# A change to a kernel

A Trainium2 kernel in raw Bass. Each change is traced through the code before it is run; then its result is given, and at the end why.

## The inputs

From the reference program:

~~~python
D_MODEL = 1024
BATCH = 1
SEQ = 256
DEPTH = 1
SB_HEADS = 8
SB_HEAD_DIM = 64
MLA_HEADS = 8
QK_NOPE_DIM = 64
QK_ROPE_DIM = 32
V_HEAD_DIM = 64
Q_LORA_RANK = 256
KV_LORA_RANK = 128
SB_WIDTH = SB_HEADS * SB_HEAD_DIM
MLA_WIDTH = MLA_HEADS * V_HEAD_DIM
D_MIX = SB_WIDTH + MLA_WIDTH
IN_COLS = 3 * SB_WIDTH + Q_LORA_RANK + KV_LORA_RANK + QK_ROPE_DIM
D_FF = 2816
CONV_WIDTH = 3
PLE_DIM = 256
Q_BLOCK = 128
ROPE_THETA = 10000.0
NORM_EPS = 1e-6
MAX_POS_OFFSET = 4096
MEM_LEN = 256
HEAD_DIM = 64
NSA_HEADS = 8
NSA_GROUPS = 2
NSA_HPG = NSA_HEADS // NSA_GROUPS
NSA_WIDTH = NSA_HEADS * HEAD_DIM
KV_WIDTH = NSA_GROUPS * HEAD_DIM
CMP_BLOCK = 32
CMP_STRIDE = 16
CMP_HIDDEN = 256
SLC_BLOCK = 64
SLC_TOPK = 16
WINDOW = 512
NSA_Q_BLOCK = 64
FORCE = 1e6
CONV_WIDTH_2 = 512
CONV_KSIZE = 31
MEM_HEADS = 4
MEM_HEAD_DIM = 128
MEM_WIDTH = MEM_HEADS * MEM_HEAD_DIM
N_BRANCH = 3
D_FF_2 = -(-8 * D_MODEL // (3 * 256)) * 256
RMS_EPS = 1e-6
LN_EPS = 1e-5
def setup_inputs(seed=0):
    out = dict(first_inputs(seed))
    for name, value in second_inputs(seed + 1).items():
        if name != "x":
            out[name + "_2"] = value
    return out
def setup_inputs(seed=0):
    import zlib
    import numpy as np
    out = dict(_drawn_inputs(seed))
    spreads = {}
    factors = {'conv_b': 7.264,
     'g_ple_gate': 5.782,
     'b_ple_gate': 8.0,
     'norm_mix_2': 8.0,
     'nsa_qk_norm_2': 8.0,
     'cmp_pos_2': 23.732,
     'conv_b_2': 42.63,
     'conv_ln_g_2': 36.495,
     'conv_ln_b_2': 64.0,
     'norm_mem_2': 8.0,
     'mem_qk_norm_2': 8.0,
     'norm_ffn_2': 6.423}
    for name, (base, spread) in spreads.items():
        noise = np.random.default_rng([zlib.crc32(name.encode()), seed]).standard_normal(out[name].shape)
        drawn = base * np.exp(spread * noise) if base else spread * noise
        out[name] = __import__('jax').numpy.asarray(drawn.astype(out[name].dtype))
    for name, factor in factors.items():
        out[name] = (out[name] * factor).astype(out[name].dtype)
    return out
~~~

## The kernel

This version passes the check below. Parts that the changes do not touch are left out, as marked.

~~~python
import math
from contextlib import ExitStack
import numpy as np
import concourse.bass as bass
from concourse import mybir
F32 = mybir.dt.float32
F32R = mybir.dt.float32r
BF16 = mybir.dt.bfloat16
I32 = mybir.dt.int32
ALU = mybir.AluOpType
ACT = mybir.ActivationFunctionType
AX = mybir.AxisListType
P = 128
S = 256
D = 1024
DC = D // P
QT = S // P
HEADS = 8
DH = 64
ROPE = 32
FF = 2816
FC = FF // P
KSIZE = 31
MEMH = 4
CMP = 15
CSTEP = 16
EPS = 1e-6
LN_EPS = 1e-5
NEG = -1e30
BPT = 8
TILE = BPT * P
NRAW = 5
NSPLIT = 6
NBANK = 3
STAGES = [
# ... lines 36 to 44 left out
FIRST = {}
KC = {}
# ... lines 47 to 50 left out
NTILES = _b // BPT
assert _b % BPT == 0
OUTER = 16
UPS = [("qup", 0), ("qup", 1), ("kup", 0), ("qup", 2), ("qup", 3), ("kup", 1), ("qup", 4), ("qup", 5), ("kup", 2),
       ("qup", 6), ("qup", 7), ("kup", 3)]
DOWN_AFTER = {1: 0, 2: 1, 3: 2, 4: 3, 6: 4, 7: 5, 9: 6, 10: 7}
TAIL = [(range(4), range(OUTER, FC - 2)), (range(4), range(FC - 2, FC)), (range(4, 8), range(OUTER, FC))]
def ffn_order(up, down):
    order = []
    for q in range(FC // 2):
        order += range(FIRST[up] + 32 * q, FIRST[up] + 32 * q + 32)
        if q in DOWN_AFTER:
            c = 2 * DOWN_AFTER[q]
            order += [FIRST[down] + m * FC + k for m in range(8) for k in (c, c + 1)]
    return order + [FIRST[down] + m * FC + k for ms, ks in TAIL for m in ms for k in ks]
ORDER = []
# ... lines 67 to 80 left out
POS = {b: i for i, b in enumerate(ORDER)}
assert sorted(ORDER) == list(range(NTILES * BPT))
def runs(n):
    out = []
    for i, b in enumerate(ORDER[n * BPT:(n + 1) * BPT]):
        t, at = divmod(b, BPT)
        if out and out[-1][1] == t and out[-1][2] + out[-1][3] == at and out[-1][0] + out[-1][3] == i:
            out[-1][3] += 1
        else:
            out.append([i, t, at, 1])
    return out
RUNS = [runs(n) for n in range(NTILES)]
LANDED = []
for _n in range(NTILES):
    LANDED.append((LANDED[_n - NRAW] if _n >= NRAW else 0) + 16 * len(RUNS[_n]))
FFN_TILES = {POS[FIRST[u] + i] // BPT for u in ("up", "up2") for i in range(16 * FC)}
FFN_TILES |= {POS[FIRST[u] + i] // BPT for u in ("down", "down2") for i in range(8 * FC)}
def lo_on_vector(n):
    return n % 3 == 2 if n not in FFN_TILES else n % 3 != 0
# ... lines 100 to 103 left out
FILL = {
# ... lines 105 to 110 left out
AFTER = {9: ("ln", "norm"), 10: ("ln", "silu")}
FILL_TURNED = [("brconv", 2)]
FILL_OUT = [("brconv", 3), ("brconv", 4), ("brconv", 5)]
FILL_SPLIT = [("brconv", 6), ("brconv", 7)]
# ... lines 115 to 138 left out
OUTS = outputs()
OUT = {o: i for i, o in enumerate(OUTS)}
TM = {n for n, _, _, o in STAGES if o == "tm"}
BLOCKS = {n: k * m for n, k, m, _ in STAGES}
def last_block(o):
    name, m = o
    if name == "stat" or (name in TM and m == 0):
        return None
    if name in TM:
        return POS[FIRST[name] + BLOCKS[name] - 1]
    if name.removesuffix("g") in ("brmem", "brconv"):
        return POS[FIRST[name.removesuffix("g")] + 12 * m + (7 if name.endswith("g") else 11)]
    return POS[FIRST[name] + (m + 1) * KC[name] - 1]
# ... lines 152 to 157 left out
PLAIN_STATS = ("gk", "gv", "kcT", "vc", "lnmean")
FFN_OUTS = {(n, m) for n in ("up", "up2") for m in range(2 * FC)} | {("stat", "memk0"), ("stat", "memk1")}
BANK, PREV, FREE_COUNT = {}, {}, {}
# ... lines 161 to 178 left out
S_USES = ([("sb", u) for u in range(4)] + [("mla", u) for u in range(8)] + [("mem", u) for u in range(2)]
          + [("cmp", u) for u in range(2)] + [("slc", u) for u in range(4)] + [("win", u) for u in range(4)])
T_USES = [("cum", u) for u in range(4)] + [("osb", 0)] + [("mla", u) for u in range(8)] + [("omla", 0)]
T_USES += [("mem", 0), ("mem", 1), ("omem", 0)]
T_USES += [("cmp", u) for u in range(2)] + [("slc", u) for u in range(4)] + [("win", u) for u in range(4)]
T_USES += [("onsa", 0)]
O_USES = [u for u in S_USES]
T_COUNT, _c = {}, 0
for _u in T_USES:
    if _u[0] not in ("cum", "osb", "omla", "omem", "onsa"):
        _c += 1
        T_COUNT[_u] = _c
SU = {u: i for i, u in enumerate(S_USES)}
TU = {u: i for i, u in enumerate(T_USES)}
OU = {u: i for i, u in enumerate(O_USES)}
UNITS = [u for u in S_USES if u[0] != "sb"]
UI = {u: i for i, u in enumerate(UNITS)}
UNITS2 = UNITS[8:]
CONSTS = [
    ("g_pre_mix", 8), ("g_q_lat", 2), ("g_kv_lat", 1), ("g_grp_sb", 4), ("g_grp_mla", 4), ("g_post_mix", 8),
    ("g_pre_ffn", 8), ("conv_w", 3 * 2 * FC), ("conv_b", 2 * FC), ("g_post_ffn", 8), ("g_ple_gate", 8),
    ("b_ple_gate", 8), ("g_post_ple", 8), ("norm_mix_2", 8), ("nsa_qk_norm_2", 4), ("cmp_pos_2", 32),
    ("conv_w_2", 4 * KSIZE), ("conv_b_2", 4), ("conv_ln_g_2", 4), ("conv_ln_b_2", 4), ("norm_mem_2", 8),
    ("mem_qk_norm_2", 2), ("norm_ffn_2", 8), ("freq", 1), ("sign", 1),
]
COL, _c = {}, 0
for _n, _w in CONSTS:
    COL[_n] = _c
    _c += _w
NCONST = _c
MEMK_AT = {2: 0, 4: 1}
MEM_SCALE = P ** -0.5
BIAS_STEP = 6
MID_STEP = 4
EARLY_TAPS = 44
def bases(pairs):
    out, c = {}, 0
    for name, n in pairs:
        out[name] = c
        c += n
    return out
NORMS = [("h1", 8), ("qlat", 2), ("kvlat", 1), ("mem", 8), ("postmix", 8),
         ("preffn", 8), ("memk0", 1), ("memk1", 1), ("postffn", 8), ("plegate", 8), ("postple", 8), ("mix2", 8), ("ks", 2), ("kw", 2),
         ("q0", 2), ("q1", 2), ("qm0", 2), ("qm1", 2), ("kc", 1), ("lnvar", 4), ("ffn2", 8)]
SQ0 = bases(NORMS)
RT_ORDER = ["h1", "qlat", "kvlat", "mem", "osb", "omla", "postmix", "preffn", "memk0", "memk1", "postffn", "plegate",
            "postple", "mix2", "ks", "kw", "q0", "q1", "qm0", "qm1", "kc", "lnvar", "ffn2"]
RT = {n: i for i, n in enumerate(RT_ORDER)}
TN0 = bases([("h1", 4), ("ql", 1), ("kvl", 1), ("mem", 4), ("xn2", 4)])
SPLITS = [("h1", 8), ("ql", 2), ("kvl", 1), ("mem", 8), ("o", 8), ("ffn", 8), ("a", FC), ("p", 2), ("ph", 8),
          ("xn2", 8), ("bk", 1), ("bv", 1), ("om", 4), ("cv", 4), ("on", 4), ("y", 8), ("hf", 8), ("a2", FC)]
SP0 = bases(SPLITS)
X0 = bases([("postmix", 4), ("postffn", 4), ("postple", 4), ("wout", 8), ("final", 8)])
O_SPLIT = {"osb": SP0["o"], "omla": SP0["o"] + 4, "omem": SP0["om"], "onsa": SP0["on"]}
def program(nc, stream, xT, memT, pT, pos, consts, w2, out):
    ctx = ExitStack()
    with ctx:
        def sb(name, shape, dt=F32):
            return ctx.enter_context(nc.sbuf_tensor(name, shape, dt))
        def sem(name):
            return ctx.enter_context(nc.semaphore(name))
        raw = sb("raw", [P, NRAW, TILE])
        whi = sb("whi", [P, NSPLIT, TILE], F32R)
        wlo = sb("wlo", [P, NSPLIT, TILE], F32R)
        CV = sb("CV", [P, NCONST])
        X = sb("X", [P, DC, S])
        Y = sb("Y", [P, DC, S])
        SQ = sb("SQ", [P, DC, S])
        HA = sb("HA", [P, DC, 2 * S], F32R)
        HB = sb("HB", [P, DC, 2 * S], F32R)
        HL = sb("HL", [P, 4, 2 * S], F32R)
        KMEM = sb("KMEM", [P, MEMH, S])
        VMEM = sb("VMEM", [P, QT, 512])
        RTT = sb("RTT", [P, 2, 2 * S])
        RS = sb("RS", [P, 2 * S])
        RSF = sb("RSF", [P, S])
        ident = sb("ident", [P, P])
        ones = sb("ones", [P, P])
        ones64 = sb("ones64", [P, P])
        lower = sb("lower", [P, P])
        identb = sb("identb", [P, P], BF16)
        causalb = sb("causalb", [P, P], BF16)
        cmpb = sb("cmpb", [P, QT, CMP], BF16)
        valid = sb("valid", [P, QT])
        eps = sb("eps", [P, 2])
        warmed = sb("warmed", [P, 16])
        hbp = sb("hbp", [P, 8])
        strictb = sb("strictb", [P, P], BF16)
# ... lines 267 to 272 left out
        def region(*tensors):
            with ExitStack() as stack:
                return [stack.enter_context(nc.sbuf_tensor(n, s, d)) for n, s, d in tensors]
# ... lines 276 to 291 left out
        PROD = ctx.enter_context(nc.psum_tensor("PROD", [P, NBANK, 512], F32))
        SC = ctx.enter_context(nc.psum_tensor("SC", [P, 1024], F32))
        TP = ctx.enter_context(nc.psum_tensor("TP", [P, 1024], F32))
        OP = ctx.enter_context(nc.psum_tensor("OP", [P, 512], F32))
        PR1 = Y[:, :, :].rearrange("p c s -> p (c s)").rearrange("p (b n) -> p b n", b=2)
        MEMX = [KMEM[:, :, :], VMEM[:, :, :].rearrange("p q n -> p (q n)").rearrange("p (c s) -> p c s", c=4)]
        VM = SQ[:, 0:4, :].rearrange("p c s -> p (c s)").rearrange("p (q n) -> p q n", q=QT)
        UT = TP[:, :].rearrange("p (c s) -> p c s", c=4)
        UU = Y[:, 4:8, :].rearrange("p (a b) s -> p a b s", a=2)
        GT = OMEM[:, 0, :].rearrange("p (k s) -> p k s", k=2)
        ONSA = KMEM[:, :, :].rearrange("p c s -> p (c s)").rearrange("p (q n) -> p q n", q=QT)
        W2 = Y[:, :, :].rearrange("p c s -> p (c s)")
        OMLA = KS1[:, :, :].rearrange("p c s -> p (c s)").rearrange("p (q n) -> p q n", q=QT)
        OSB = QS[:, :, :].rearrange("p c s -> p (c s)").rearrange("p (q n) -> p q n", q=QT)
        S2 = CW[:, 0:4 * S].rearrange("p (m g s) -> p m g s", m=2, g=2)
        TB = CW[:, 4 * S:4 * S + 64 * CMP].rearrange("p (m c n) -> p m c n", m=2, c=16)
        TG = CW[:, :].rearrange("p (m s) -> p m s", m=8)
        KSQ = Y[:, :, :].rearrange("p c s -> p (c s)")
        PT = SQ[:, 4:8, :].rearrange("p c s -> p (c s)")
        consts_in = sem("consts_in")
        x_in = [sem(f"x_in{i}") for i in range(2)]
        mem_in = sem("mem_in")
        p_in = sem("p_in")
        pos_in = sem("pos_in")
        raw_in = [sem(f"raw_in{i}") for i in range(NRAW)]
        masks = sem("masks")
        hi_done = sem("hi_done")
        lo_vector = sem("lo_vector")
        lo_pool = sem("lo_pool")
        w_used = sem("w_used")
        y_done = sem("y_done")
        y_free = [sem(f"y_free{i}") for i in range(8)]
        sq_ready = sem("sq_ready")
        rt_ready = sem("rt_ready")
        rs_ready = sem("rs_ready")
        tn_ready = sem("tn_ready")
        a_hi = sem("a_hi")
        a_lo = sem("a_lo")
        x_ready = sem("x_ready")
        angles = sem("angles")
        sincos = sem("sincos")
        s_ready = sem("s_ready")
        sb_z = sem("sb_z")
        sb_l = sem("sb_l")
        qm_ready = sem("qm_ready")
        sb_arg = sem("sb_arg")
        sb_a = sem("sb_a")
        mx_ready = sem("mx_ready")
        p_ready = sem("p_ready")
        t_ready = sem("t_ready")
        t_free = sem("t_free")
        o_ready = sem("o_ready")
        o_free = sem("o_free")
        o_normed = sem("o_normed")
        conv0 = sem("conv0")
        gelu_done = sem("gelu_done")
        act_out = sem("act_out")
        conv_done = sem("conv_done")
        gate_tanh = sem("gate_tanh")
        gated = sem("gated")
        act2_out = sem("act2_out")
        ge_ready = sem("ge_ready")
        bias_half = sem("bias_half")
        th_done = sem("th_done")
        w2_in = sem("w2_in")
        y_sum = sem("y_sum")
        ln_biased = sem("ln_biased")
        ln_centred = sem("ln_centred")
        ln_scaled = sem("ln_scaled")
        ln_z = sem("ln_z")
        silu_done = sem("silu_done")
        cmp_sum = sem("cmp_sum")
        conv_u = sem("conv_u")
        conv_end = sem("conv_end")
        gate_in = sem("gate_in")
        gate_th = sem("gate_th")
        attn_in = sem("attn_in")
        qm_normed = sem("qm_normed")
        onsa_done = sem("onsa_done")
        vchain = sem("vchain")
        schain = sem("schain")
        pchain = sem("pchain")
        stored = sem("stored")
        def split_wait(eng, n):
            eng.wait_ge(lo_vector if lo_on_vector(n) else lo_pool, LO_COUNT[n])
        def product(o):
            k = BANK[o]
            if k <= NBANK:
                bank = PROD[:, k, :] if k < NBANK else OP[:, :]
                return bank[:, o[1] % 2 * S:o[1] % 2 * S + S] if o[0] == "wo" else bank
            at = (k - 4) % 2 * 512 + o[1] % 2 * S
            return (SC if k < 6 else TP)[:, at:at + S]
        def wait_product(eng, o):
            last = last_block(o)
            if last is not None and last % BPT == BPT - 1:
                eng.wait_ge(w_used, last // BPT + 1)
            else:
                eng.wait_ge(y_done, Y_COUNT[o])
        def free(o):
            return y_free[BANK[o]]
        def wait_freed(eng, o):
            if o[0] == "brnsa":
                eng.wait_ge(a_lo, SP0["y"] + o[1] + 1)
            elif o in FREE_COUNT:
                eng.wait_ge(y_free[BANK[o]], FREE_COUNT[o])
            else:
                eng.wait_ge(rt_ready, RT[o[1]] + 1)
        def wait_turned(eng, use):
            if use[0] in O_SPLIT:
                eng.wait_ge(a_lo, O_SPLIT[use[0]] + 4)
            elif use[0] == "cum":
                eng.wait_ge(sb_arg, use[1] + 1)
            else:
                eng.wait_ge(t_free, T_COUNT[use])
        def end_tile(o):
            last = last_block(o)
            return -1 if last is None else (last + 1) // BPT - 1
        def unit_shape(unit):
            kind, u = unit
            if kind == "mem":
                return 4, S, QT, u, 0
            if kind == "cmp":
                return HEADS, CMP, 1, u, 0
            if kind == "mla":
                return 2, P * (u // 4 + 1), u // 4 + 1, u // 4, 2 * (u % 4)
            return 4, P * (u // 2 + 1), u // 2 + 1, u // 2, 4 * (u % 2)
        def half_at(unit):
            return unit[1] % 2 * 512 if unit[0] == "mla" else 0
        def score_at(unit, j):
            kind = unit[0]
            if kind in ("mla", "mem"):
                return half_at(unit) + j * S
            return j % 2 * 512 + j // 2 * (CMP if kind == "cmp" else S)
# ... lines 425 to 460 left out
            def select(t, op, fill, base, pattern, mult):
                nc.gpsimd.affine_select(out=t, in_=t, compare_op=op, fill=fill, base=base, pattern=pattern,
                                        channel_multiplier=mult).then_inc(pchain, 1)
# ... lines 464 to 489 left out
        def _(pe):
            def begin(o):
                if PREV[o] is not None:
                    wait_freed(pe, PREV[o])
                return product(o)
# ... lines 495 to 507 left out
            def fm(stage, m, H, need=None, base=0):
                k = KC[stage]
                dst = begin((stage, m))[:, 0:S]
                for c in range(k):
                    if need is not None:
                        pe.wait_ge(a_lo, need + c + 1)
                    blk3(dst, FIRST[stage] + m * k + c, H[:, base + c, 0:S], H[:, base + c, S:2 * S],
                         c == 0, c == k - 1, c == k - 1)
# ... lines 516 to 547 left out
            def stat(name, chunks, mat=ones, wide=False):
                dst = begin(("stat", name))
                if wide:
                    pe.wait_ge(sq_ready, SQ0[name] + dict(NORMS)[name])
                    nc.tensor.matmul(dst, mat[:, :], chunks, start=True, stop=True).then_inc(y_done, 1)
                    return
                for i in range(len(chunks)):
                    pe.wait_ge(sq_ready, SQ0[name] + i + 1)
                    w = 2 * CMP if name == "kc" else S
                    last = nc.tensor.matmul(dst[:, 0:w], mat[:, :], chunks[i][:, 0:w], start=i == 0,
                                            stop=i == len(chunks) - 1)
                last.then_inc(y_done, 1)
            def s_begin(use):
                kind, u = use
                if kind == "sb" or kind == "mla" and u < 2:
                    if kind == "mla" or u:
                        pe.wait_ge(sb_z, u if kind == "sb" else 4)
                else:
                    pe.wait_ge(p_ready, UI[("mla", u - 2) if kind == "mla" else S_USES[SU[use] - 1]] + 1)
            def t_begin(use):
                def halves(x):
                    return (x[1] % 2,) if x[0] == "mla" else (0, 1)
                for half in halves(use):
                    before = [x for x in T_USES[:TU[use]] if half in halves(x)]
                    if before:
                        wait_turned(pe, before[-1])
            def o_begin(use):
                if OU[use]:
                    pe.wait_ge(o_free, OU[use])
            def sb_scores(u):
                s_begin(("sb", u))
# ... lines 579 to 589 left out
            def sb_cum(u):
                pe.wait_ge(sb_l, u + 1)
                t_begin(("cum", u))
                for j in range(2):
                    c, h = 512 * j, 2 * u + j
                    nc.tensor.matmul(TP[:, c:c + S], lower[:, :], E0[:, h, 0:S], start=True, stop=False,
                                     skip_group_check=True)
                    nc.tensor.matmul(TP[:, c + P:c + S], ones[:, :], E0[:, h, S:384], start=False, stop=True,
                                     skip_group_check=True)
                    last = nc.tensor.matmul(TP[:, c + S:c + 384], lower[:, :], E0[:, h, S:384], start=True, stop=True,
                                            skip_group_check=True)
                last.then_inc(t_ready, 1)
            def sb_pv(u):
                pe.wait_ge(sb_a, u + 1)
# ... lines 604 to 648 left out
            def turn(unit, PR):
                nh, kw, nkb, qt, h0 = unit_shape(unit)
                pe.wait_ge(p_ready, UI[unit] + 1)
                t_begin(unit)
                b = UI[unit] % 2
                for j in range(nh):
                    for kb in range(nkb):
                        w = min(P, kw)
                        i = j * nkb + kb + half_at(unit) // P
                        last = nc.tensor.transpose(TP[0:w, i * P:(i + 1) * P],
                                                   PR[:, b, j * kw + kb * P:j * kw + kb * P + w], ident[:, :])
                last.then_inc(t_ready, 1)
            def pv(unit):
                kind, u = unit
                nh, kw, nkb, qt, h0 = unit_shape(unit)
                wait_turned(pe, unit)
                o_begin(unit)
                w = min(P, kw)
                for j in range(nh):
                    h = h0 + j
                    dv = P if kind == "mem" else DH
                    for kb in range(nkb):
                        if kind == "mla":
                            v = VM[:, kb, h * DH:(h + 1) * DH]
                        elif kind == "mem":
                            v = VMEM[:, kb, h * P:(h + 1) * P]
                        elif kind == "cmp":
                            v = VC[0:CMP, h // 4, :]
                        else:
                            c = (P if kind == "win" else 0) + (h // 4) * DH
                            v = VS2[:, kb, c:c + DH]
                        i = j * nkb + kb + half_at(unit) // P
                        last = nc.tensor.matmul(OP[:, j * dv:(j + 1) * dv], PT[0:w, i * P:(i + 1) * P], v,
                                                start=kb == 0, stop=kb == nkb - 1, skip_group_check=True)
                last.then_inc(o_ready, 1)
            def turn_out(use, src, ready, count):
                pe.wait_ge(ready, count)
                t_begin(use)
                for c in range(4):
                    for qt in range(QT):
                        last = nc.tensor.transpose(TP[:, c * S + qt * P:c * S + (qt + 1) * P],
                                                   src[:, qt, c * P:(c + 1) * P], ident[:, :])
                last.then_inc(t_ready, 1)
            pe.wait_ge(masks, 1)
            stat("h1", [SQ[:, c, :] for c in range(8)])
            for m in range(4):
                fm("lat", m, HA, SP0["h1"] if m == 0 else None)
            fm("sbq", 0, HA)
            fm("sbq", 1, HA)
            stat("qlat", [SQ[:, c, :] for c in range(2)])
            stat("kvlat", [SQ[:, 2, :]])
            stat("mem", [QM[:, c, :] for c in range(8)])
            fm("sbq", 2, HA)
            fm("sbq", 3, HA)
            for m in range(4):
                fm("sbk", m, HA)
                if m:
                    wait_freed(pe, ("sbk", m - 1))
                    sb_scores(m - 1)
            tm("sbv", 512, HA, ks=range(0, 2))
            wait_freed(pe, ("sbk", 3))
            sb_scores(3)
            for u in range(3):
                tm("sbv", 512, HA, ks=range(2 + 2 * u, 4 + 2 * u))
                sb_cum(u)
            for name, m in UPS:
                if name == "qup":
                    fm("qup", m, HL, SP0["ql"] if m == 0 else None)
                    if m == 0:
                        sb_cum(3)
                else:
                    if m == 1:
                        wait_freed(pe, ("sbv", 1))
                    if m:
                        sb_pv(m - 1)
                    fm("kup", m, HL, SP0["kvl"] if m == 0 else None, base=2)
            sb_pv(3)
            def wo_half(m, h):
                o = ("wo", m)
                if h == 0:
                    begin(o)
                    if m >= 6:
                        pe.wait_ge(o_free, OU[("mla", 7)] + 1)
                for c in range(4 * h, 4 * h + 4):
                    if m == 0:
                        pe.wait_ge(a_lo, SP0["o"] + c + 1)
                    blk3(product(o), FIRST["wo"] + m * 8 + c, HA[:, c, 0:S], HA[:, c, S:2 * S],
                         c == 0 and m % 2 == 0, c == 7, c == 7)
# ... lines 737 to 741 left out
            fm("memk", 0, HB, SP0["mem"])
            turn_out(("osb", 0), OSB, o_normed, 2)
            pe.wait_ge(qm_ready, 2)
            wo_half(0, 0)
# ... lines 746 to 757 left out
            wo_half(7, 0)
            turn_out(("omla", 0), OMLA, o_normed, 4)
            for m in range(8):
                wo_half(m, 1)
# ... lines 762 to 765 left out
            def ffn(up, down, need, need_a):
                def partial(m, c):
                    blk3(product((down, m)), FIRST[down] + m * FC + c, ACTS[:, c, 0:S], ACTS[:, c, S:2 * S],
                         c == 0 and m % 2 == 0, c == FC - 1, c == FC - 1)
                for q in range(FC // 2):
# ... lines 771 to 775 left out
                    if q in DOWN_AFTER:
                        c0 = 2 * DOWN_AFTER[q]
                        pe.wait_ge(a_lo, need_a + c0 + 2)
                        for m in range(8):
                            partial(m, c0), partial(m, c0 + 1)
                for ms, cs in TAIL:
                    for m in ms:
# ... lines 783 to 801 left out
            def pair(i):
                return SQ[:, 2 * i:2 * i + 2, :].rearrange("p c s -> p (c s)")
# ... lines 804 to 820 left out
            def turn_hidden(kv):
                wait_freed(pe, (("cmpk", "cmpv")[kv], 1))
                dst = begin(("stat", ("gk", "gv")[kv]))
                for k in range(2):
                    last = nc.tensor.transpose(dst[:, k * 2 * CMP:(k + 1) * 2 * CMP],
                                               GT[0:2 * CMP, kv, k * P:(k + 1) * P],
                                               ident[0:2 * CMP, 0:2 * CMP])
                last.then_inc(y_done, 1)
# ... lines 829 to 894 left out
            for i, unit in enumerate(UNITS2):
# ... lines 896 to 900 left out
                if i == 2:
                    turn_out(("omem", 0), OMEM, o_free, OU[("mem", 1)] + 1)
                for item in FILL.get(i, []):
                    fill(item, UNITS2[i - 1] if i >= MID_STEP and item == FILL[i][0] else None)
# ... lines 905 to 908 left out
            for item in FILL_OUT:
                fill(item)
            turn_out(("onsa", 0), ONSA, onsa_done, 1)
            for item in FILL_SPLIT:
                fill(item)
# ... lines 914 to 922 left out
        def _(act):
            done = {"hi": 0, "links": 0, "warm": 0}
            def link(ins):
                done["links"] += 1
                ins.then_inc(schain, 1)
                act.wait_ge(schain, done["links"])
            def weights(upto):
                while done["hi"] < min(upto, NTILES):
                    n = done["hi"]
                    act.wait_ge(raw_in[n % NRAW], LANDED[n])
                    if n >= NSPLIT:
                        act.wait_ge(w_used, n - NSPLIT + 1)
                    nc.scalar.activation(whi[:, n % NSPLIT, :], raw[:, n % NRAW, :], ACT.Copy).then_inc(hi_done, 1)
                    done["hi"] += 1
            def ahead(o):
                weights(end_tile(o) + 1 + NSPLIT)
            def warm(function):
                nc.scalar.activation(warmed[:, done["warm"]:done["warm"] + 1], eps[:, 0:1], function)
                done["warm"] += 1
            def squares(name, c, src, at=None):
                nc.scalar.activation(SQ[:, c if at is None else at, :], src, ACT.Square).then_inc(sq_ready, 1)
            def root(name, features, width=S, which=0):
                wait_product(act, ("stat", name))
                if RT[name] >= 2:
                    act.wait_ge(rs_ready, RT[name] - 1)
                nc.scalar.activation(RTT[:, RT[name] % 2, 0:width], product(("stat", name))[:, 0:width], ACT.Sqrt,
                                     bias=eps[:, which:which + 1], scale=1.0 / features).then_inc(rt_ready, 1)
            def high(H, c, src, gain=1.0):
                nc.scalar.activation(H[:, c, 0:S], src, ACT.Copy, scale=gain).then_inc(a_hi, 1)
            def normed_high(H, name, chunks, gain, base=0):
                for c in range(chunks):
                    if c % 2 == 0:
                        act.wait_ge(tn_ready, TN0[name] + c // 2 + 1)
                    high(H, base + c, SQ[:, base + c, :], CV[:, COL[gain] + c:COL[gain] + c + 1])
            def down_tiles(o):
                if o[1] // 4 in DOWN_AFTER:
                    for k in range(2):
                        weights(end_tile(o) + 2 + k + NSPLIT)
            def out_block(o, m, gain=None):
                wait_product(act, (o[0], m | 1))
                src = product(o)[:, 0:S]
                squares(None, m, src)
                scale = 1.0 if gain is None else CV[:, COL[gain] + m:COL[gain] + m + 1]
                nc.scalar.activation(Y[:, m, :], src, ACT.Copy, scale=scale).then_inc(free(o), 1)
                ahead(o)
            def exps(unit, PR, scale):
                nh, kw, nkb, qt, h0 = unit_shape(unit)
                i = UI[unit]
                b = i % 2
                s = i % 4
                act.wait_ge(mx_ready, i + 1)
                if i >= 2:
                    act.wait_ge(t_ready, TU[UNITS[i - 2]] + 1)
                if i >= 4:
                    act.wait_ge(o_free, OU[UNITS[i - 4]] + 1)
                for j in range(nh):
                    at = score_at(unit, j)
                    last = nc.scalar.activation(PR[:, b, j * kw:(j + 1) * kw], SC[:, at:at + kw], ACT.Exp,
                                                bias=mx[:, s, j:j + 1], scale=scale,
                                                accum_out=sums[:, s, j:j + 1])
                last.then_inc(p_ready, 1)
            def token_squares(i, src, qt):
                nc.scalar.activation(Z[:, 4:6, 0:S], src[:, qt, :].rearrange("p (c s) -> p c s", c=2), ACT.Square,
                                     accum_out=ssq[:, i, qt:qt + 1]).then_inc(schain, 1)
                done["links"] += 1
                act.wait_ge(schain, done["links"])
            def token_root(name, i):
                nc.scalar.activation(srt[:, i, :], ssq[:, i, :], ACT.Sqrt, bias=eps[:, 0:1],
                                     scale=1.0 / 512).then_inc(rt_ready, 1)
            def turned_high(H, use, gain, base):
                act.wait_ge(t_ready, TU[use] + 1)
                for c in range(4):
                    g = 1.0 if gain is None else CV[:, COL[gain] + c:COL[gain] + c + 1]
                    high(H, base + c, TP[:, c * S:(c + 1) * S], g)
            act.wait_ge(masks, 1)
            warm(ACT.Sin)
            for c in range(8):
                if c % 4 == 0:
                    act.wait_ge(x_in[c // 4], 16)
                squares("h1", c, X[:, c, :])
            weights(1)
            act.wait_ge(consts_in, 16)
            act.wait_ge(angles, 2)
            nc.scalar.activation(SIN[:, :], SIN[:, :], ACT.Sin).then_inc(sincos, 1)
            nc.scalar.activation(COS[:, :], COS[:, :], ACT.Sin).then_inc(sincos, 1)
            root("h1", D)
            normed_high(HA, "h1", 8, "g_pre_mix")
            nc.scalar.activation(hbp[:, :], CV[:, COL["b_ple_gate"]:COL["b_ple_gate"] + 8], ACT.Copy,
                                 scale=0.5).then_inc(bias_half, 1)
            weights(NSPLIT)
            act.wait_ge(a_lo, SP0["h1"] + 8)
            for m in range(3):
                wait_product(act, ("lat", m))
                src = product(("lat", m))[:, 0:S]
                squares(None, m, src)
                nc.scalar.activation(Y[:, 4 + m, :], src, ACT.Copy).then_inc(free(("lat", m)), 1)
                ahead(("lat", m))
            def copy_out(o, dst, width=S, scale=1.0):
                wait_product(act, o)
                nc.scalar.activation(dst, product(o)[:, 0:width], ACT.Copy, scale=scale).then_inc(free(o), 1)
                ahead(o)
            def sb_softplus(u):
                act.wait_ge(sb_z, u + 1)
                nc.scalar.activation(E0[:, 2 * u:2 * u + 2, :], Z[:, 2 * u:2 * u + 2, :],
                                     ACT.Softplus).then_inc(sb_l, 1)
            def sb_weights(u):
                act.wait_ge(sb_arg, u + 1)
                z = Z[:, 2 * u:2 * u + 2, :]
                nc.scalar.activation(z, z, ACT.Exp).then_inc(sb_a, 1)
# ... lines 1032 to 1046 left out
            def mem_high(cs):
                for c in cs:
                    if c % 2 == 0:
                        act.wait_ge(tn_ready, TN0["mem"] + c // 2 + 1)
                    high(HB, c, SQ[:, c, :], CV[:, COL["norm_mem_2"] + c:COL["norm_mem_2"] + c + 1])
# ... lines 1052 to 1082 left out
            for qt in range(QT):
                token_squares(0, OSB, qt)
            token_root("osb", 0)
            warm(ACT.Exp)
            scale_mla = (DH + ROPE) ** -0.5
            exps(("mla", 0), PR1, scale_mla)
            turned_high(HA, ("osb", 0), "g_grp_sb", 0)
            exps(("mla", 1), PR1, scale_mla)
            copy_out(("memk", 0), KMEM[:, 0, :])
# ... lines 1092 to 1099 left out
            token_squares(1, OMLA, 1)
            token_root("omla", 1)
            weights(POS[FIRST["wo"]] // BPT + 3 + NSPLIT)
            turned_high(HA, ("omla", 0), "g_grp_mla", 4)
            for m in range(8):
                out_block(("wo", m), m, "g_post_mix")
# ... lines 1106 to 1118 left out
            def conv_first(j, g):
                o = ("up", 2 * j + g)
                ahead(o)
                wait_freed(act, o)
                if j >= 2:
                    act.wait_ge(act_out, j - 1)
                ch = g * FC + j
                nc.scalar.activation(YC[:, j % 2, g, :], UU[:, j % 2, g, :], ACT.Identity,
                                     scale=CV[:, COL["conv_w"] + 2 * 2 * FC + ch:COL["conv_w"] + 2 * 2 * FC + ch + 1],
                                     bias=CV[:, COL["conv_b"] + ch:COL["conv_b"] + ch + 1]).then_inc(conv0, 1)
            def gelu(j):
                act.wait_ge(conv_done, 2 * j + 1)
                nc.scalar.activation(G1[:, j % 2, 0, :], YC[:, j % 2, 0, :],
                                     ACT.Gelu_apprx_tanh).then_inc(gelu_done, 1)
            def act_high(j):
                act.wait_ge(act_out, j + 1)
                high(ACTS, j, G1[:, j % 2, 1, :])
# ... lines 1136 to 1220 left out
            def head_block(o, dst, at):
                wait_product(act, o)
                src = product(o)[:, 0:S]
                squares(None, at, src)
                nc.scalar.activation(dst, src, ACT.Copy).then_inc(free(o), 1)
                ahead(o)
# ... lines 1227 to 1230 left out
            for kv in range(2):
                act.wait_ge(cmp_sum, kv + 1)
                nc.scalar.activation(BS[:, kv, 0, :, :], TB[:, kv, :, :], ACT.Copy).then_inc(a_hi, 1)
            head_block(("q2", 2), QN[:, 2, :], 6)
            head_block(("q2", 3), QN[:, 3, :], 7)
# ... lines 1236 to 1253 left out
            def nsa_gate(o, m):
                wait_product(act, o)
                nc.scalar.activation(TG[:, m, :], product(o)[:, 0:S], ACT.Tanh, scale=0.5).then_inc(free(o), 1)
                ahead(o)
# ... lines 1258 to 1316 left out
            for i, unit in enumerate(UNITS2):
                exps(unit, PR2, MEM_SCALE if unit[0] == "mem" else DH ** -0.5)
                if i == 2:
                    turned_high(HB, ("omem", 0), None, 4)
                if i == BIAS_STEP:
                    act.wait_ge(conv_end, 1)
# ... lines 1323 to 1328 left out
                nh, kw, nkb, qt, h0 = unit_shape(unit)
                act.wait_ge(t_ready, TU[unit] + 1)
                act.wait_ge(o_ready, OU[UNITS[UI[unit] - 1]] + 1)
                w, n = min(P, kw), nh * nkb * P
# ... lines 1333 to 1335 left out
            for item in FILL_TURNED + FILL_OUT:
                fill(item)
            turned_high(HL, ("onsa", 0), None, 0)
            for item in FILL_SPLIT:
                fill(item)
# ... lines 1341 to 1377 left out
        def _(dve):
            done = {"lo": 0, "links": 0}
            def link(ins):
                done["links"] += 1
                ins.then_inc(vchain, 1)
                dve.wait_ge(vchain, done["links"])
            def weights(upto):
                while done["lo"] < min(upto, NTILES):
                    n = done["lo"]
                    done["lo"] += 1
                    if not lo_on_vector(n):
                        continue
                    dve.wait_ge(hi_done, n + 1)
                    nc.vector.tensor_tensor(wlo[:, n % NSPLIT, :], raw[:, n % NRAW, :],
                                            whi[:, n % NSPLIT, :].bitcast(F32), ALU.subtract).then_inc(lo_vector, 1)
            def ahead(o):
                weights(end_tile(o) + 1 + NSPLIT)
            def inverse_root(name, width=S, dst=RS):
                dve.wait_ge(rt_ready, RT[name] + 1)
                nc.vector.reciprocal(dst[:, 0:width], RTT[:, RT[name] % 2, 0:width]).then_inc(rs_ready, 1)
                dve.wait_ge(rs_ready, RT[name] + 1)
            def rs2():
                return RS[:, 0:S].unsqueeze(1).to_broadcast((P, 2, S))
            def scaled(name, src, chunks, base=0):
                if SP0[name]:
                    dve.wait_ge(a_lo, SP0[name])
                for c in range(0, chunks, 2):
                    n = min(2, chunks - c)
                    part = src[c // 4][:, c % 4:c % 4 + n, :] if name == "mem" else src[:, c:c + n, :]
                    o, i = SQ[:, base + c:base + c + n, :], part
                    r = rs2() if n == 2 else RS[:, 0:S].unsqueeze(1)
                    nc.vector.tensor_tensor(o, i, r, ALU.mult).then_inc(tn_ready, 1)
                dve.wait_ge(tn_ready, TN0[name] + (chunks + 1) // 2)
            def low(H, name, c, src, gain=1.0, base=0):
                dve.wait_ge(a_hi, SP0[name] + c + 1)
                nc.vector.scalar_tensor_tensor(out=H[:, base + c, S:2 * S], in0=src, scalar=gain,
                                               in1=H[:, base + c, 0:S].bitcast(F32), op0=ALU.mult,
                                               op1=ALU.subtract).then_inc(a_lo, 1)
            def normed_low(H, name, tn, chunks, gain, base=0):
                for c in range(chunks):
                    low(H, name, c, SQ[:, base + c, :], CV[:, COL[gain] + c:COL[gain] + c + 1], base)
            def copy_out(o, dst, width=S):
                wait_product(dve, o)
                nc.vector.tensor_copy(dst, product(o)[:, 0:width]).then_inc(free(o), 1)
                ahead(o)
            def rotated(src, table, dst, turns):
                link(nc.vector.tensor_tensor(turns, src, table, ALU.mult))
                return nc.vector.tensor_tensor(dst, turns[0:32], turns[32:64], ALU.add)
# ... lines 1426 to 1442 left out
            def take_turned(unit):
                nh, kw, nkb, qt, h0 = unit_shape(unit)
                dve.wait_ge(t_ready, TU[unit] + 1)
                at = half_at(unit)
                if unit[0] == "mla" and unit[1] >= 2:
                    dve.wait_ge(o_ready, OU[("mla", unit[1] - 2)] + 1)
                elif unit[0] != "mla":
                    dve.wait_ge(o_ready, OU[UNITS[UI[unit] - 1]] + 1)
                w = min(P, kw)
                n = nh * nkb * P
                nc.vector.tensor_copy(PT[0:w, at:at + n], TP[0:w, at:at + n]).then_inc(t_free, 1)
            def take_out(unit, dst, dv):
                nh, kw, nkb, qt, h0 = unit_shape(unit)
                b = UI[unit] % 4
                dve.wait_ge(p_ready, UI[unit] + 1)
                link(nc.vector.reciprocal(rsum[:, b, 0:nh], sums[:, b, 0:nh]))
                dve.wait_ge(o_ready, OU[unit] + 1)
                nc.vector.tensor_tensor(dst[:, qt, h0 * dv:(h0 + nh) * dv].rearrange("p (h d) -> p h d", h=nh),
                                        OP[:, 0:nh * dv].rearrange("p (h d) -> p h d", h=nh),
                                        rsum[:, b, 0:nh].unsqueeze(2).to_broadcast((P, nh, dv)),
                                        ALU.mult).then_inc(o_free, 1)
# ... lines 1464 to 1477 left out
            def x_low(name, gain, chunks):
                for k in chunks:
                    low(HA, name, k, X[:, k, :], CV[:, COL[gain] + k:COL[gain] + k + 1])
# ... lines 1481 to 1524 left out
            def sb_scaled(u):
                dve.wait_ge(s_ready, u + 1)
                nc.vector.tensor_scalar(Z[:, 2 * u:2 * u + 2, :],
                                        SC[:, :].rearrange("p (h k) -> p h k", h=2)[:, :, 0:384],
                                        DH ** -0.5, None, ALU.mult).then_inc(sb_z, 1)
            def sb_argument(u):
                dve.wait_ge(t_ready, TU[("cum", u)] + 1)
                z = Z[:, 2 * u:2 * u + 2, :]
                nc.vector.scalar_tensor_tensor(out=z, in0=TP[:, :].rearrange("p (h k) -> p h k", h=2)[:, :, 0:384],
                                               scalar=-1.0, in1=z, op0=ALU.mult, op1=ALU.add).then_inc(sb_arg, 1)
            def take_sb(u):
                dve.wait_ge(o_ready, OU[("sb", u)] + 1)
                nc.vector.tensor_copy(OSB[:, :, u * P:(u + 1) * P],
                                      OP[:, 0:S].rearrange("p (q d) -> p q d", q=2)).then_inc(o_free, 1)
            def rope_queries(h, turns):
                for i in range(4):
                    wait_freed(dve, ("qup", h + i))
                rotated(QM[64:128, h:h + 4, :], COS[64:128, :].unsqueeze(1).to_broadcast((64, 4, S)),
                        QM[64:96, h:h + 4, :], turns).then_inc(qm_ready, 1)
            def follow(o):
                wait_product(dve, o)
                ahead(o)
            def mem_scaled(cs):
                for c in cs:
                    nc.vector.tensor_tensor(SQ[:, c:c + 2, :], MEMX[c // 4][:, c % 4:c % 4 + 2, :], rs2(),
                                            ALU.mult).then_inc(tn_ready, 1)
            def mem_low(cs):
                for c in cs:
                    low(HB, "mem", c, SQ[:, c, :], CV[:, COL["norm_mem_2"] + c:COL["norm_mem_2"] + c + 1])
# ... lines 1554 to 1576 left out
                nc.vector.tensor_copy(VS1[:, qt, :], product(o)).then_inc(free(o), 1)
            def take_kup(m):
                o = ("kup", m)
                wait_product(dve, o)
                nc.vector.tensor_copy(KM[0:64, 2 * m, :], product(o)[0:64, 0:S]).then_inc(vchain, 1)
                done["links"] += 1
                nc.vector.tensor_copy(KM[0:64, 2 * m + 1, :], product(o)[64:128, 0:S]).then_inc(free(o), 1)
            sb_argument(3)
            take_kup(0)
            take_sb(0)
            take_kup(1)
            rope_queries(0, Y[64:128, 0:4, :])
            take_sb(1)
            take_kup(2)
            take_sb(2)
            rope_queries(4, E0[64:128, 0:4, 0:S])
            take_sb(3)
            def head_norm(name, dst, gain, g=None):
                inverse_root(name, 2 * S)
                for i in range(2):
                    last = nc.vector.scalar_tensor_tensor(out=dst[i], in0=dst[i], scalar=gain,
                                                          in1=RS[:, i * S:(i + 1) * S], op0=ALU.mult, op1=ALU.mult)
                link(last)
            scale_mla = (DH + ROPE) ** -0.5
            def token_norm(name, i, dst):
                dve.wait_ge(rt_ready, RT[name] + 1)
                nc.vector.reciprocal(rst[:, i, :], srt[:, i, :]).then_inc(rs_ready, 1)
                dve.wait_ge(rs_ready, RT[name] + 1)
                for qt in range(QT):
                    nc.vector.tensor_scalar(dst[:, qt, :], dst[:, qt, :], rst[:, i, qt:qt + 1], None,
                                            ALU.mult).then_inc(o_normed, 1)
            def turned_low(H, use, name, gain, base, c0=0):
                for c in range(4):
                    g = 1.0 if gain is None else CV[:, COL[gain] + c:COL[gain] + c + 1]
                    dve.wait_ge(a_hi, SP0[name] + c0 + c // 2 * 2 + 2)
                    nc.vector.scalar_tensor_tensor(out=H[:, base + c, S:2 * S], in0=TP[:, c * S:(c + 1) * S],
                                                   scalar=g, in1=H[:, base + c, 0:S].bitcast(F32), op0=ALU.mult,
                                                   op1=ALU.subtract).then_inc(a_lo, 1)
            maxima(("mla", 0), scale_mla)
            maxima(("mla", 1), scale_mla)
            for qt in range(QT):
                o = ("vup", qt)
                wait_product(dve, o)
                nc.vector.tensor_copy(VM[:, qt, :], product(o)).then_inc(free(o), 1)
                if qt == 0:
                    token_norm("osb", 0, OSB)
            weights(FIRST["qup"] // BPT + 2 + NSPLIT)
            turned_low(HA, ("osb", 0), "o", "g_grp_sb", 0)
            for u in range(8):
                take_turned(("mla", u))
                if u < 6:
                    maxima(("mla", u + 2), scale_mla)
                if u:
                    take_out(("mla", u - 1), OMLA, DH)
                if u == 4:
                    weights(POS[FIRST["wo"]] // BPT + 2 + NSPLIT)
            take_out(("mla", 7), OMLA, DH)
            token_norm("omla", 1, OMLA)
            turned_low(HA, ("omla", 0), "o", "g_grp_mla", 4, 4)
            for m in range(8):
                wait_product(dve, ("wo", m))
                ahead(("wo", m))
            inverse_root("postmix")
            residual("postmix", split=("ffn", "g_pre_ffn"))
            for m in range(4):
                wait_product(dve, ("memk", m))
                ahead(("memk", m))
            inverse_root("preffn", dst=RSF)
            def up_scaled(j, g):
                o = ("up", 2 * j + g)
                wait_product(dve, o)
                nc.vector.tensor_tensor(UU[:, j % 2, g, :], product(o)[:, 0:S], RSF[:, :], ALU.mult).then_inc(
                    free(o), 1)
# ... lines 1650 to 1662 left out
            def down_tiles(o):
                if o[1] // 4 in DOWN_AFTER:
                    for k in range(2):
                        weights(end_tile(o) + 2 + k + NSPLIT)
            def act_mul(j):
                dve.wait_ge(gelu_done, j + 1)
                dve.wait_ge(conv_done, 2 * j + 2)
                if j >= 2:
                    dve.wait_ge(a_lo, SP0["a"] + j - 1)
                nc.vector.tensor_tensor(G1[:, j % 2, 1, :], G1[:, j % 2, 0, :], YC[:, j % 2, 1, :],
                                        ALU.mult).then_inc(act_out, 1)
# ... lines 1674 to 1747 left out
            for kv in range(2):
                dve.wait_ge(a_hi, SP0["bk"] + kv + 1)
                nc.vector.tensor_tensor(BS[:, kv, 1, :, :], TB[:, kv, :, :], BS[:, kv, 0, :, :].bitcast(F32),
                                        ALU.subtract).then_inc(a_lo, 1)
# ... lines 1752 to 1762 left out
            done["links"] += 1
            taps = [(c, k) for c0 in (0, 2) for k in range(KSIZE - 1, -1, -1) for c in (c0, c0 + 1)]
            at_tap = {}
            done["taps"] = 0
# ... lines 1767 to 1919 left out
            for i, unit in enumerate(UNITS2):
# ... lines 1921 to 1929 left out
                if i == 2:
                    turned_low(HB, ("omem", 0), "om", None, 4)
                if i < BIAS_STEP:
                    conv_taps(len(taps) if i == BIAS_STEP - 1 else 10 if i == 1 else 14)
# ... lines 1934 to 1943 left out
            for item in FILL_OUT:
                fill(item)
            turned_low(HL, ("onsa", 0), "on", None, 0)
            for item in FILL_SPLIT:
                fill(item)
            def y_low(m):
                o = ("brnsa", m)
                dve.wait_ge(a_hi, SP0["y"] + m + 1)
                nc.vector.scalar_tensor_tensor(out=HB[:, m, S:2 * S], in0=product(o)[:, 0:S], scalar=0.5,
                                               in1=HB[:, m, 0:S].bitcast(F32), op0=ALU.mult,
                                               op1=ALU.subtract).then_inc(a_lo, 1)
# ... lines 1955 to 2002 left out
def rows_to_partitions(v):
    return v.reshape(-1, P).T
def fm_blocks(w):
    k, m = w.shape
    return w.reshape(k // P, P, m // P, P).transpose(1, 2, 0, 3).reshape(P, -1)
def tm_blocks(w):
    k, m = w.shape
    return w.reshape(k // P, P, m).transpose(1, 0, 2).reshape(P, -1)
def swapped(w):
    return np.concatenate([w[:, ROPE // 2:ROPE], w[:, :ROPE // 2]], axis=1)
def padded(w, m):
    return np.concatenate([w, np.zeros((w.shape[0], m - w.shape[1]), w.dtype)], axis=1)
# ... lines 2015 to 2032 left out
    def pairs(g, u):
        return np.stack([g.reshape(D, FC, P), u.reshape(D, FC, P)], axis=2).reshape(D, -1)
# ... lines 2035 to 2070 left out
    def features(x):
        return np.ascontiguousarray(x.reshape(S, -1, P).transpose(2, 1, 0))
# ... lines 2073 to 2094 left out
def kernel(**inputs):
    import concourse.bacc as bacc
    from concourse.bass_utils import run_bass_kernel_spmd
    nc = bacc.Bacc("TRN2", target_bir_lowering=False, num_devices=1)
    arrays = lay_out(inputs)
    aps = [nc.dram_tensor(n, v.shape, mybir.dt.from_np(v.dtype), kind="ExternalInput").ap() for n, v in arrays.items()]
    out = nc.dram_tensor("out", (P, DC, S), F32, kind="ExternalOutput").ap()
    program(nc, *aps, out)
    got = run_bass_kernel_spmd(nc, [arrays], core_ids=[0]).results[0]["out"]
    return np.asarray(got).transpose(2, 1, 0).reshape(1, S, D)
~~~

## The check

Each version is built for the chip and then run in the instruction-level simulator with its race detector on. The run must end, and the outputs must be finite and agree with the reference within bounds. A version can fail by a data race, a semaphore race, a deadlock, NaN or inf, wrong values, a read of memory that it has not written, or a refusal by the build. The simulator fills memory that was never written with NaN and refuses most reads of bytes that still belong to an earlier tile.

## Change 1, to the kernel above

~~~diff
--- before.py
+++ after.py
@@ -229,6 +229,7 @@
           ("xn2", 8), ("bk", 1), ("bv", 1), ("om", 4), ("cv", 4), ("on", 4), ("y", 8), ("hf", 8), ("a2", FC)]
 SP0 = bases(SPLITS)
 X0 = bases([("postmix", 4), ("postffn", 4), ("postple", 4), ("wout", 8), ("final", 8)])
+TURNED = ["osb", "omla", "omem", "onsa"]
 O_SPLIT = {"osb": SP0["o"], "omla": SP0["o"] + 4, "omem": SP0["om"], "onsa": SP0["on"]}
 def program(nc, stream, xT, memT, pT, pos, consts, w2, out):
     ctx = ExitStack()
@@ -340,6 +341,7 @@
         p_ready = sem("p_ready")
         t_ready = sem("t_ready")
         t_free = sem("t_free")
+        t_half = sem("t_half")
         o_ready = sem("o_ready")
         o_free = sem("o_free")
         o_normed = sem("o_normed")
@@ -688,6 +690,8 @@
                     for qt in range(QT):
                         last = nc.tensor.transpose(TP[:, c * S + qt * P:c * S + (qt + 1) * P],
                                                    src[:, qt, c * P:(c + 1) * P], ident[:, :])
+                    if c == 1:
+                        last.then_inc(t_half, 1)
                 last.then_inc(t_ready, 1)
             pe.wait_ge(masks, 1)
             stat("h1", [SQ[:, c, :] for c in range(8)])
@@ -990,8 +994,10 @@
                 nc.scalar.activation(srt[:, i, :], ssq[:, i, :], ACT.Sqrt, bias=eps[:, 0:1],
                                      scale=1.0 / 512).then_inc(rt_ready, 1)
             def turned_high(H, use, gain, base):
-                act.wait_ge(t_ready, TU[use] + 1)
+                act.wait_ge(t_half, TURNED.index(use[0]) + 1)
                 for c in range(4):
+                    if c == 2:
+                        act.wait_ge(t_ready, TU[use] + 1)
                     g = 1.0 if gain is None else CV[:, COL[gain] + c:COL[gain] + c + 1]
                     high(H, base + c, TP[:, c * S:(c + 1) * S], g)
             act.wait_ge(masks, 1)
@@ -1608,7 +1614,7 @@
             def turned_low(H, use, name, gain, base, c0=0):
                 for c in range(4):
                     g = 1.0 if gain is None else CV[:, COL[gain] + c:COL[gain] + c + 1]
-                    dve.wait_ge(a_hi, SP0[name] + c0 + c // 2 * 2 + 2)
+                    dve.wait_ge(a_hi, SP0[name] + c0 + c + 1)
                     nc.vector.scalar_tensor_tensor(out=H[:, base + c, S:2 * S], in0=TP[:, c * S:(c + 1) * S],
                                                    scalar=g, in1=H[:, base + c, 0:S].bitcast(F32), op0=ALU.mult,
                                                    op1=ALU.subtract).then_inc(a_lo, 1)
~~~

### Trace

1. Hunks in order.
- New list `TURNED`; it indexes the new semaphore's counts.
- New semaphore `t_half`.
- `turn_out`: the last transpose of c == 1 increments `t_half`; touches TP columns 0..511.
- `turned_high`: the first wait becomes `t_half` >= index+1; the `t_ready` wait moves to c == 2.
- `turned_low`: the `a_hi` wait goes from `c // 2 * 2 + 2` to `c + 1`.

2. TP layout. TP is [128, 1024] fp32, 4 KiB per partition, so two banks of 512 columns. With S = 256, chunks c = 0, 1 (columns 0..511) are the first bank and c = 2, 3 (columns 512..1023) the second. Every access `TP[:, c * S:(c + 1) * S]` spans all 128 partitions, so all four quadrants.

3. The semaphore. One more is added to roughly 80, far below 256. Does any instruction get two increments? In `turn_out`, `t_half` sits on the transpose c = 1, qt = 1 and `t_ready` on c = 3, qt = 1, which are different instructions. The build has nothing new to refuse here.

4. Counts of `t_half`. PE calls `turn_out` for osb, omla, omem (i == 2) and onsa, in that order, giving 1, 2, 3, 4. ACT calls `turned_high` in the same order and waits for `TURNED.index(use[0]) + 1` = 1, 2, 3, 4. Each value has one producer, and the counts agree.

5. Does `t_half` cover all four transposes of the first bank? The Trainium skill, "TensorE: Matmul & The Clock Gate", states that matmuls start and end in program order and that a transpose is a matmul, so the increment on the fourth covers the first three. It rides on an engine instruction, not on a nop.

6. ACT against PE. After `t_half`, ACT reads columns 0..255 and 256..511, while PE may still write columns 512..1023. These are different banks. Before c = 2 ACT runs `act.wait_ge(t_ready, TU[use] + 1)`, so its second-bank reads follow all PE writes. That line closes the PE/ACT pair.

7. What else did the old early `t_ready` wait order? ACT's writes to `H[:, base + c, 0:S]` for c = 0, 1 now follow only `t_half`. All PE matmuls that read H earlier precede `turn_out` in program order and finish before the `t_half` transpose, by step 5. Nothing lies between the two increments except transposes reading `src` and `ident`. The write-after-read on H stays ordered.

8. DVE against PE. For c = 0, 1 DVE waits on `a_hi` from ACT copies that followed `t_half`. For c = 2 it waits for count +3, from ACT's c = 2 copy, which followed `t_ready`. Both banks are complete when DVE reads them. The read `in1=H[:, base + c, 0:S]` needs ACT's chunk c, which is count `c + 1`, so the data dependency holds.

9. DVE against ACT. Take osb with B = `SP0["o"]` = 8+2+1+8 = 19, c0 = 0. ACT's `high` gives `a_hi` = 20, 21, 22, 23 for c = 0..3.
- Old waits: c = 0, 1 need 21; c = 2, 3 need 23. DVE entered a bank only after ACT had finished both reads of it.
- New waits: 20, 21, 22, 23.
- At `a_hi` = 20, DVE reads TP columns 0..255. ACT's next instruction reads columns 256..511 with no wait between c = 0 and c = 1. Both are in the first bank.
- At 22, DVE reads 512..767 while ACT reads 768..1023, both in the second bank.

Does any line order DVE's c = 0 against ACT's c = 1? ACT waits only on `t_half` and `t_ready` in `turned_high`, and DVE's only wait in `turned_low` is the lowered one. Before it, DVE's `weights` waits on `hi_done`, whose increments for those tiles are not tied to ACT's c = 1 copy in the printed lines. Nothing closes the pair.

10. Is a pair of reads a fault? The Trainium skill, "PSUM — Partial Sum Buffer", states that two different engines on one bank and quadrant collide, a ScalarE read with a VectorE read included, even on disjoint columns, and that colliding readers get wrong data. The pair in step 9 is exactly that case.

11. Later uses. omla has c0 = 4, so the waits are 24..27 against the old 25, 25, 27, 27, with the same overlap. omem and onsa repeat it. The reuse of TP is unchanged: `wait_turned` still needs `a_lo` >= `O_SPLIT` + 4, and DVE's c = 3 still follows ACT's last read. No wait grew, so no cycle appears. Bodies such as maxima, fill and blk3 are partly left out and are not relied on.

12. Weighing. The `t_half` split is sound by steps 4 to 8. The lowered `a_hi` wait leaves ScalarE and VectorE reads of one TP bank unordered, first at osb, c = 0 against c = 1. The missing order is structural and present in all four uses, though the actual overlap depends on timing. The forecast is a PSUM bank conflict reported as a data race.

Verdict before the run: it fails with a data race (chance of passing: 10 in 100).

### Result

The version failed with a data race.

~~~text
PsumBankConflict: PSUM bank conflict (core 0): DVE READ(TP) and the earlier Activation READ(TP) both use PSUM bank 5, partitions 0-31, and nothing orders them: the earlier instruction is Activation instruction #110 and engine DVE is only synchronized with Activation instructions through #109.
Prior Instruction I-8451 : ACT Activation out=[dt.float32r@HA_set+512:[[4096, 128], [1, 256]]] in=[dt.float32@TP_set+256:[[1024, 128], [1, 256]], 0, dt.float32@CV_set+12:[[443, 128], [1, 1]], 0] func=ActivationFunctionType.Copy  update:S[a_hi]++1
Current Instruction I-10303 : DVE TensorScalarPtr wait:S[a_hi]>=20 out=[dt.float32r@HA_set+256:[[4096, 128], [1, 256]]] in=[dt.float32@TP_set:[[1024, 128], [1, 256]], dt.float32@CV_set+11:[[443, 128], [1, 1]], dt.float32@HA_set:[[4096, 128], [1, 256]]] op0=AluOpType.mult reverse0=False op1=AluOpType.subtract reverse1=False apply_transpose=False is_tensor_scalar_addr=False is_scalar_tensor_tensor=True is_tensor_tensor_scan=False negate_second_output=False  update:S[a_lo]++1
~~~

## Trying a fix

Step 9 found this fault: DVE's wait `a_hi` >= 20 admits its read of `TP` columns 0..255 while Activation instruction #110 reads from column 256, both in bank 5. The lowered wait in `turned_low` set it off. A repair can let DVE enter a bank only after ACT's second copy from it, as `c // 2 * 2 + 2` does.

~~~diff
--- before.py
+++ after.py
@@ -1615,5 +1615,5 @@
                 for c in range(4):
                     g = 1.0 if gain is None else CV[:, COL[gain] + c:COL[gain] + c + 1]
-                    dve.wait_ge(a_hi, SP0[name] + c0 + c + 1)
+                    dve.wait_ge(a_hi, SP0[name] + c0 + c // 2 * 2 + 2)
                     nc.vector.scalar_tensor_tensor(out=H[:, base + c, S:2 * S], in0=TP[:, c * S:(c + 1) * S],
                                                    scalar=g, in1=H[:, base + c, 0:S].bitcast(F32), op0=ALU.mult,
~~~

DVE's waits for osb become 21, 21, 23, 23, so each bank is read by DVE only after both ACT copies from it, in all four uses. ACT still starts on `t_half` and crosses to the second bank after `t_ready`, while DVE may read the first bank beside it. The remaining risk is a left-out call of `turn_out` that shifts the `t_half` counts, or a left-out wait that relied on the early `t_ready`; both look small. Chance of passing: 92 in 100.

The patched version passed the check.

The patched version passed, so the restored wait removes the reported fault, and the check found no other; it was not run on a chip. It cures the fault: `t_half` and ACT's early start stay, and only the one-chunk wait is given up, with its overlap of DVE and ACT inside one bank. One line in `turned_low` mends all four uses. The forecast's doubts about left-out `turn_out` calls and waits were guesses, which the pass settles only in the simulator.

## Why change 1 failed

The rule comes from the Trainium skill, "PSUM — Partial Sum Buffer": two engines may not touch one bank and quadrant at once, two reads of disjoint columns included. Before the change, `c // 2 * 2 + 2` kept DVE out of a bank until ACT's two reads of it had finished. By that page, a chip on which the reads overlap raises `PSUM_COLLISION` and mostly returns wrong data.

The trace in hindsight. Step 9 decided it, with step 10 supplying the rule, and both hold. Step 9's remark that DVE's `hi_done` wait does not close the pair leaned on tile counts from left-out lines; the message settles it for the reported pair. The patched version differs only in this wait and keeps `t_half`, and its pass agrees with steps 4 to 7. Step 8 argues for the lowered counts, which the patched version does not use, so it rests on reading alone. The second-bank pair and the omla, omem and onsa repeats of steps 9 and 11 were not reported; the restored wait removes them by the same arithmetic.

To carry over. When a wait between two engines that access one PSUM tensor is lowered, map each access to its 2 KiB bank and its 32-partition quadrants, and check that every two accesses by different engines to one bank and quadrant stay ordered, reads against reads included. Satisfying the SBUF data dependency alone is not enough.
